# A change to a kernel

A Trainium2 kernel in Tile for eight cores. Each change is traced through the code before it is run; then its result is given, and at the end why.

## The inputs

From the reference program:

~~~python
D_MODEL = 1024
BATCH = 1
SEQ = 512
DEPTH = 2
SSM_EXPAND = 2
SSM_D_INNER = SSM_EXPAND * D_MODEL
SSM_HEAD_DIM = 64
SSM_HEADS = SSM_D_INNER // SSM_HEAD_DIM
SSM_GROUPS = 4
SSM_STATE = 128
SSM_CONV = 4
SSM_CHUNK = 128
SSM_CONV_DIM = SSM_D_INNER + 2 * SSM_GROUPS * SSM_STATE
DIFF_HEADS = 8
DIFF_HEAD_DIM = 64
DIFF_QK_WIDTH = DIFF_HEADS * 2 * DIFF_HEAD_DIM
DIFF_V_WIDTH = DIFF_HEADS * 2 * DIFF_HEAD_DIM
ATTN_BLOCK = 128
ROPE_THETA = 10000.0
D_FF = 4 * D_MODEL
N_ADA = 6
EPS = 1e-5
IN_PROJ_WIDTHS = (SSM_D_INNER, SSM_CONV_DIM, SSM_HEADS, DIFF_QK_WIDTH, DIFF_QK_WIDTH, DIFF_V_WIDTH, D_MODEL, D_MODEL)
IN_PROJ_WIDTH = sum(IN_PROJ_WIDTHS)
kernel_name = "hybrid_ssd_diffattn_gated_block"
_drawn_inputs = setup_float32
def setup_float32(seed: int = 0) -> dict:
    key = jax.random.key(0)
    ks = jax.random.split(key, 32)
    f32 = jnp.float32
    L = DEPTH
    def nrm(k, shape, scale):
        return jax.random.normal(k, shape, f32) * scale
    u_dt = jax.random.uniform(ks[10], (L, SSM_HEADS), f32)
    dt0 = jnp.exp(u_dt * (math.log(0.1) - math.log(0.001)) + math.log(0.001))
    dt_bias = dt0 + jnp.log(-jnp.expm1(-dt0))
    a0 = jax.random.uniform(ks[11], (L, SSM_HEADS), f32, 1.0, 16.0)
    return {
        "x": nrm(ks[0], (BATCH, SEQ, D_MODEL), 1.0),
        "c": nrm(ks[1], (BATCH, D_MODEL), 1.0),
        "w_ada": nrm(ks[2], (L, D_MODEL, N_ADA * D_MODEL), 0.5 * D_MODEL ** -0.5),
        "b_ada": nrm(ks[3], (L, N_ADA * D_MODEL), 0.02),
        "norm1_g": 1.0 + nrm(ks[4], (L, D_MODEL), 0.05),
        "w_in": nrm(ks[5], (L, D_MODEL, IN_PROJ_WIDTH), D_MODEL ** -0.5),
        "conv_w": nrm(ks[6], (L, SSM_CONV, SSM_CONV_DIM), SSM_CONV ** -0.5),
        "conv_b": nrm(ks[7], (L, SSM_CONV_DIM), 0.02),
        "dt_bias": dt_bias,
        "a_log": jnp.log(a0),
        "d_skip": 1.0 + nrm(ks[12], (L, SSM_HEADS), 0.1),
        "ssm_norm_g": 1.0 + nrm(ks[13], (L, SSM_D_INNER), 0.05),
        "lam_q1": nrm(ks[14], (L, DIFF_HEAD_DIM), 0.1),
        "lam_k1": nrm(ks[15], (L, DIFF_HEAD_DIM), 0.1),
        "lam_q2": nrm(ks[16], (L, DIFF_HEAD_DIM), 0.1),
        "lam_k2": nrm(ks[17], (L, DIFF_HEAD_DIM), 0.1),
        "subln_g": 1.0 + nrm(ks[18], (L, 2 * DIFF_HEAD_DIM), 0.05),
        "w_ssm_out": nrm(ks[19], (L, SSM_D_INNER, D_MODEL), SSM_D_INNER ** -0.5),
        "w_attn_out": nrm(ks[20], (L, DIFF_V_WIDTH, D_MODEL), DIFF_V_WIDTH ** -0.5),
        "w_out": nrm(ks[21], (L, D_MODEL, D_MODEL), D_MODEL ** -0.5),
        "norm2_g": 1.0 + nrm(ks[22], (L, D_MODEL), 0.05),
        "w_ff1": nrm(ks[23], (L, D_MODEL, D_FF), D_MODEL ** -0.5),
        "w_ff2": nrm(ks[24], (L, D_FF, D_MODEL), D_FF ** -0.5),
        "final_g": 1.0 + nrm(ks[25], (D_MODEL,), 0.05),
    }
def setup_float32(seed=0):
    import zlib
    import numpy as np
    out = dict(_drawn_inputs(seed))
    spreads = {}
    factors = {'norm1_g': 2.825,
     'conv_b': 8.0,
     'd_skip': 22.428,
     'ssm_norm_g': 4.93,
     'lam_q1': 3.178,
     'lam_k1': 3.831,
     'lam_q2': 3.069,
     'lam_k2': 4.256,
     'subln_g': 6.879}
    for name, (base, spread) in spreads.items():
        noise = np.random.default_rng([zlib.crc32(name.encode()), seed]).standard_normal(out[name].shape)
        drawn = base * np.exp(spread * noise) if base else spread * noise
        out[name] = __import__('jax').numpy.asarray(drawn.astype(out[name].dtype))
    for name, factor in factors.items():
        out[name] = (out[name] * factor).astype(out[name].dtype)
    return out
def setup_inputs():
    return {k: jnp.asarray(v).astype(jnp.bfloat16) for k, v in setup_float32(0).items()}
~~~

## The kernel

This version passes the check below. Parts that the changes do not touch are left out, as marked.

~~~python
import math
import einops
import numpy as np
import ml_dtypes
import concourse.bass as bass
from concourse import mybir
ACT = mybir.ActivationFunctionType
OP = mybir.AluOpType
AX = mybir.AxisListType
BF = mybir.dt.bfloat16
F32 = mybir.dt.float32
F32R = mybir.dt.float32r
GROUPS = [list(range(8))]
DEPTH, D, S = 2, 1024, 512
PIECES = (128, 256, 128)
NH = len(PIECES)
START = [sum(PIECES[:i]) for i in range(NH)]
NCH = [n // 128 for n in PIECES]
EPS = 1e-5
NEG = -1e30
C_Z, C_XBC, C_DT, C_Q, C_K, C_V, C_GS, C_GA = 0, 2048, 5120, 5152, 6176, 7200, 8224, 9248
ALL = ("core_a", "core_b", "hbm")
# ... lines 23 to 38 left out
def lambda_init(l):
    return 0.8 - 0.6 * math.exp(-0.3 * l)
def constants():
# ... lines 42 to 49 left out
    for m in range(128):
        if m % 64 < 32:
            perm[m + 32, m] = -1.0
        else:
            perm[m - 32, m] = 1.0
    mats = np.concatenate([ident, triu, -triu, slow, ones, mask_a, perm, mask_t], axis=1)
    inv = 1.0 / (10000.0 ** (np.arange(0, 64, 2, dtype=np.float32) / 64))
    ang = np.arange(S, dtype=np.float32)[None, :] * inv[:, None]
    cos = np.tile(np.cos(ang), (4, 1))
    sin = np.tile(np.sin(ang), (4, 1))
    return mats.astype(ml_dtypes.bfloat16), np.concatenate([cos, sin], axis=1).astype(np.float32)
OFFSETS = {}
def schedule(g, offsets):
# ... lines 63 to 200 left out
def kernel(tc, ins, outs):
# ... lines 202 to 207 left out
        def __init__(self, tile, idx, ops=()):
            self.tile, self.idx, self.ops = tile, idx, ops
        def __getitem__(self, key):
            key = key if isinstance(key, tuple) else (key,)
            view = tuple(k if isinstance(k, (int, slice)) else slice(None) for k in key)
            return Ref(self.tile, self.idx[view], self.ops + (lambda ap: ap[key],))
        def rearrange(self, pat, **kw):
            return Ref(self.tile, einops.rearrange(self.idx, pat, **kw), self.ops + (lambda ap: ap.rearrange(pat, **kw),))
        def unsqueeze(self, d):
            return Ref(self.tile, np.expand_dims(self.idx, d), self.ops + (lambda ap: ap.unsqueeze(d),))
        def to_broadcast(self, shape):
            return Ref(self.tile, np.broadcast_to(self.idx, shape), self.ops + (lambda ap: ap.to_broadcast(shape),))
        def bitcast(self, dt_):
            return Ref(self.tile, self.idx, self.ops + (lambda ap: ap.bitcast(dt_),))
        def real(self):
            ap = self.tile.real
            for op in self.ops:
                ap = op(ap)
            return ap
        @property
        def n(self):
            return self.idx[0].size
        @property
        def span(self):
            i = self.idx[0]
            return int(i.min()), int(i.max())
    class Buffer:
        def __init__(self, pool, shape, dt_, name, tag):
            self.pool, self.shape, self.dt, self.name, self.tag = pool, list(shape), dt_, name, tag
            self.real, self.users, self.end = None, 0, 0.0
            self.writes, self.reads, self.loads, self.nodes = [], [], [], set()
            self.older, self.at = None, 2.4
            self.idx = np.broadcast_to(np.arange(int(np.prod(shape[1:]))).reshape((1, *shape[1:])), shape)
        def alloc(self):
            self.real = self.pool.raw.tile(self.shape, self.dt, name=self.name, tag=self.tag)
        def __getitem__(self, key):
            return Ref(self, self.idx)[key]
    class Pool:
        def __init__(self, rec, raw, bufs):
            self.rec, self.raw, self.bufs, self.now, self.free = rec, raw, bufs, False, {}
            self.last = {}
        def tile(self, shape, dt_, name, tag=None):
            b = Buffer(self, shape, dt_, name, tag or name)
            if self.now:
                b.alloc()
                b.older = self.last.get(b.tag)
                self.last[b.tag] = b
            else:
                self.free.setdefault(b.tag, [0.0] * self.bufs)
            return b
    class Node:
        def __init__(self, eng, reads, writes, cost, go):
            self.eng, self.reads, self.writes, self.cost, self.gos = eng, list(reads), list(writes), cost, [go]
            self.preds, self.succs, self.allocs, self.lat, self.dma, self.task = {}, [], [], 0.0, 0.0, 0
    LAT = {("PE", "PE"): 0.0, ("PE", "ACT"): 0.2, ("PE", "DVE"): 0.2, ("ACT", "DVE"): 0.15, ("ACT", "PE"): 0.2, ("ACT", "ACT"): 0.15,
           ("DVE", "DVE"): 0.13, ("DVE", "ACT"): 0.13, ("DVE", "PE"): 0.15, ("DVE", "Pool"): 0.25, ("ACT", "Pool"): 0.25,
           ("Pool", "PE"): 0.28, ("Pool", "DVE"): 0.25, ("Pool", "ACT"): 0.25, ("Pool", "Pool"): 0.2}
    class Recorder:
        def __init__(self, tc):
            self.nodes, self.cur, self.bulk, self.tasks = [], None, [], -1
        def task(self, fn, *args):
            self.cur = None
            self.tasks += 1
            fn(*args)
        def load(self, ref):
            ref.tile.loads.append((ref.span, len(self.bulk)))
            self.bulk.append((ref.tile, ref.n * 128 * mybir.dt.size(ref.tile.dt) / 262144))
        def depend(self, node, other, raw):
            if other is not node:
                node.preds[other] = max(node.preds.get(other, 0), raw)
# ... lines 278 to 301 left out
        def add(self, eng, reads, writes, cost, go):
# ... lines 303 to 316 left out
            return node
        def exchange(self, go, mine, every):
            mine, every = [q if isinstance(q, Ref) else q[:] for q in (mine, every)]
            node = self.add("Pool", [mine], [every], 0.25, lambda: go(mine.real(), every.real()))
            size = every.n * 128 * mybir.dt.size(every.tile.dt) / 262144
            node.lat, node.dma = 0.75 + 0.73 * size, max(0.73 * size, 0.02)
            return node
        def store(self, queue, dst, src):
            self.add("SP", [src], [], 0.1, lambda: queue.dma_start(out=dst, in_=src.real())).lat = 2.0
        def graph(self):
            bufs = list({id(q.tile): q.tile for n in self.nodes for q in n.reads + n.writes}.values())
# ... lines 328 to 376 left out
    class Engine:
        RAW = {"DVE": nc.vector, "ACT": nc.scalar, "Pool": nc.gpsimd, "PE": nc.tensor}
        def __init__(self, rec, eng):
            self.rec, self.eng = rec, eng
        def __getattr__(self, op):
            return lambda *a, **k: self.record(op, a, k)
        def record(self, op, a, k):
# ... lines 384 to 404 left out
            elif self.eng == "ACT":
                ptr = any(isinstance(k.get(w), Ref) for w in ("bias", "scale"))
                cost = 0.055 + out_.n * 0.00083 + (0.135 if ptr and len(writes) < 2 else 0.0) + (0.093 if len(writes) > 1 else 0.0)
            else:
                cost = 0.345 + 0.16 * out_.n
            raw = self.RAW[self.eng]
            def go():
                f = lambda q: q.real() if isinstance(q, Ref) else q
                getattr(raw, op)(*[f(q) for q in a], **{n_: f(q) for n_, q in k.items()})
            if op == "memset" and out_.tile.real is not None:
                go()
                return
            self.rec.add(self.eng, reads, writes, cost, go)
    from contextlib import ExitStack
    with ExitStack() as es:
        cp = es.enter_context(tc.sbuf_pool(name="const", bufs=1))
        wp = es.enter_context(tc.sbuf_pool(name="weights", bufs=1))
        tp = es.enter_context(tc.sbuf_pool(name="tmp", bufs=2))
        to = es.enter_context(tc.sbuf_pool(name="once", bufs=1))
        psw = es.enter_context(tc.psum_pool(name="psw", bufs=8))
        rec = Recorder(tc)
        V, A, P, PE = [Engine(rec, e) for e in ("DVE", "ACT", "Pool", "PE")]
        mm = PE.matmul
        cp, wp, tp, to, pmm = [Pool(rec, p, n) for p, n in ((cp, 1), (wp, 1), (tp, 2), (to, 1), (psw, 8))]
        cp.now = wp.now = True
        def pw(shape, dt_, name):
            return pmm.tile(shape, dt_, name=name, tag="mm")
        def hp(shape, dt_, name, h, l=0):
            return cp.tile(shape, dt_, name=f"{name}{h}", tag=f"{name}{h}")
        rowa = cp.tile([32, 128], BF, name="rowa")
        rowb = cp.tile([64, 128], BF, name="rowb")
        NR = [0]
        def row_dma(q, src, n):
            r0 = NR[0]
            NR[0] += n
            q.dma_start(out=rowb.real[r0:r0 + n, :], in_=src)
            return 32 + r0
        bulk = []
        def bulk_dma(out_ap, in_ap):
            d = nc.sync.dma_start(out=out_ap.real(), in_=in_ap)
            if len(bulk) >= 3:
                tc.add_manual_dep(d.ins, bulk[-2].ins.name,
                                  mybir.DependencyInfo(mybir.DependencyClass.Sync, mybir.DependencyReason.DATA), reason="pace")
            bulk.append(d)
            rec.load(out_ap)
        ropet = cp.tile([128, 2, S], F32, name="ropet")
        x_tm = cp.tile([128, 4, 128], BF, name="x_tm")
        nc.sync.dma_start(out=x_tm.real[:], in_=ins["x"][0].rearrange("(c p) d -> p c d", p=128))
        bulk_dma(ropet[:], rdram[:, :].rearrange("p (a s) -> p a s", a=2))
        pid_s = nc.sync.partition_id()
        g_s = pid_s // 2
        cst = [cp.tile([128, n * 128], BF, name=f"cst{i}") for i, n in enumerate((1, 7))]
# ... lines 457 to 460 left out
        nc.scalar.dma_start(out=cst[1].real[:, :], in_=cdram[:, 128:])
        nc.sync.dma_start(out=rowa.real[8:20, :],
                          in_=ins["b_ada"][:, :].flatten().rearrange("(a c) -> a c", c=1024)[:, bass.ds(pid_s * 128, 128)])
        r_c, r_ba, r_n1 = 0, 8, 20
        w_ada = [[wp.tile([128, 8, 128], BF, name=f"w_ada{l}{j}", tag=f"w_ada{j}") for j in range(6)] for l in range(DEPTH)]
        def load_ada(l, js):
            src = ins["w_ada"][l].rearrange("(k p) (j c) -> p k j c", p=128, c=1024)
            for j in js:
                bulk_dma(w_ada[l][j][:], src[:, :, j, bass.ds(pid_s * 128, 128)])
        W = []
        for l in range(DEPTH):
            sizes = dict(k=(8, 128), q=(8, 128), B=(8, 128), C=(8, 128), x=(8, 256), z=(8, 256), v=(8, 132), gs=(8, 128),
                         ga=(8, 128), so=(16, 128), ao=(8, 128), o=(8, 128), f1=(8, 512), f2=(4, 1024))
            W.append({n: wp.tile([128, *s], BF, name=f"w{n}{l}", tag=f"w{n}") for n, s in sizes.items()})
        def load_w(l, names):
            w = W[l]
            wi = ins["w_in"][l].rearrange("(k p) n -> p k n", p=128)
            cols = dict(k=(pid_s * 128 + C_K, 128), q=(pid_s * 128 + C_Q, 128), B=(g_s * 128 + 4096, 128),
                        C=(g_s * 128 + 4608, 128), x=(pid_s * 256 + 2048, 256), z=(pid_s * 256, 256),
                        gs=(pid_s * 128 + C_GS, 128), ga=(pid_s * 128 + C_GA, 128))
            for n in names:
# ... lines 482 to 487 left out
                else:
                    nm = {"so": "w_ssm_out", "ao": "w_attn_out", "o": "w_out", "f1": "w_ff1", "f2": "w_ff2"}[n]
                    src = ins[nm][l].rearrange("(k p) n -> p k n", p=128)
                    nk = src.shape[1]
                    parts = 2 if n in ("so", "f1", "f2") else 1
                    for i in range(parts):
                        ks = slice(i * nk // parts, (i + 1) * nk // parts)
                        bulk_dma(w[n][:, ks, :], src[:, ks, :])
        load_ada(0, (1, 0))
        load_w(0, ("k", "q"))
        dsb = cp.tile([128, 2, 4], BF, name="dsb")
        dtb = cp.tile([128, 2, 4], BF, name="dtb")
        alog = cp.tile([128, 2, 4], BF, name="alog")
# ... lines 501 to 505 left out
        coff = [pid_s * 256, pid_s * 256 + 128, g_s * 128 + 2048, g_s * 128 + 2560]
        r_cw = [row_dma(nc.sync, cw[:, bass.ds(coff[j], 128)], 8) for j in range(4)]
        r_cb = [row_dma(nc.sync, ins["conv_b"][:, bass.ds(coff[j], 128)], 2) for j in range(4)]
        r_n2 = row_dma(nc.gpsimd, ins["norm2_g"][:, :], 2)
        r_fg = row_dma(nc.gpsimd, ins["final_g"][:].unsqueeze(0), 1)
        lamv = cp.tile([128, 4, 2, 64], BF, name="lamv")
        load_w(0, ("v", "x", "B"))
        for i, n in enumerate(("lam_q1", "lam_k1", "lam_q2", "lam_k2")):
            nc.sync.dma_start(out=lamv.real[:, i], in_=ins[n][:, :].partition_broadcast(128))
        load_w(0, ("C", "z", "gs", "ga"))
        load_ada(0, (2, 4, 3, 5))
# ... lines 517 to 524 left out
        ORDER = {mybir.EngineType.PE, mybir.EngineType.Activation, mybir.EngineType.DVE}
# ... lines 526 to 528 left out
        nhalf = cp.tile([128, 4], F32, name="nhalf")
        V.memset(nhalf[:], -0.5)
        onec = cp.tile([128, 1], BF, name="onec")
        V.memset(onec[:], 1.0)
        xpad = [cp.tile([128, 4, 128], BF, name=f"xpad{i}") for i in range(2)]
        hpad = [cp.tile([128, 4, 128], BF, name=f"hpad{i}") for i in range(2)]
        for t in xpad + hpad:
            V.memset(t[:], 0.0)
        qz = [cp.tile([128, S], F32R, name=f"q{i}") for i in range(2)]
        for i in range(2):
            V.memset(qz[i][(1 - i) * 64:(2 - i) * 64, :].bitcast(F32), 0.0)
        kf = cp.tile([128, S], F32R, name="kf")
        vt = cp.tile([128, 4, 128], BF, name="vt")
        cin = [cp.tile([128, S + 4], BF, name=f"cin{j}") for j in range(4)]
        for j in range(4):
            V.memset(cin[j][:, 0:4], 0.0)
        ident_r = cp.tile([128, 128], F32R, name="ident_r")
        perm_r = cp.tile([128, 128], F32R, name="perm_r")
        vc = cp.tile([128, 96], F32, name="vc")
        x = [cp.tile([128, PIECES[h]], F32, name=f"x{h}") for h in range(NH)]
        def col(r):
            return vc[:, r:r + 1]
        cact = cp.tile([128, 8, 2], BF, name="cact")
        cth = cp.tile([128, 8], F32, name="cth")
        ada = [cp.tile([128, 6], F32, name=f"ada{l}") for l in range(DEPTH)]
        sc = [cp.tile([128, 4], F32, name=f"sc{l}") for l in range(DEPTH)]
        def ada_mm(l, j):
            ps = pw([128, 2], F32, "ada_ps")
            for k in range(8):
                mm(ps[:], lhsT=w_ada[l][j][:, k, :], rhs=cact[:, k, :], start=k == 0, stop=k == 7)
            V.tensor_scalar(out=ada[l][:, j:j + 1], in0=ps[:, 0:1], scalar1=col(r_ba + l * 6 + j), scalar2=None, op0=OP.add)
            V.tensor_tensor(out=ada[l][:, j:j + 1], in0=ada[l][:, j:j + 1], in1=ps[:, 1:2], op=OP.add)
            if j in (1, 4):
                V.scalar_tensor_tensor(out=sc[l][:, (j == 4):(j == 4) + 1], in0=ada[l][:, j:j + 1], scalar=1.0,
                                       in1=col((r_n1 if j == 1 else r_n2) + l), op0=OP.add, op1=OP.mult)
            if j == 2:
                V.tensor_scalar(out=sc[l][:, 2:3], in0=ada[l][:, 2:3], scalar1=0.5, scalar2=None, op0=OP.mult)
        TINY = 1.6
        def big(h, n=1):
            return 0.84 + n * 1.46 * PIECES[h] / 256
        def pe(h, t):
            return t * PIECES[h] / 256
        def collect(mine, every, h, kind, **pattern):
            def go(mine_, every_):
                with tc.collective(replica_groups=GROUPS, shared_outs=[every_], sems=1, stream=f"{kind}{h}") as cc:
                    inc = cc.remote_dma_broadcast_einops(every_, mine_, remote_sem=cc.sems[0], **pattern)
                    cc.wait_inc(cc.sems[0], inc, acquire=[every_])
            rec.exchange(go, mine, every)
        def bcast(mine, every, h, kind):
            collect(mine, every, h, kind, repeat="R p f -> S p R f")
        def rsqrt(ss, n, h, dt_=BF):
            nc_ = NCH[h]
            r = tp.tile([128, nc_], F32, name="rs_r", tag=f"rs_r{h}")
            rb = tp.tile([128, nc_], dt_, name="rs_b", tag=f"rs_b{h}" + str(dt_ == BF))
            V.tensor_scalar(out=r[:], in0=ss, scalar1=1.0 / n, scalar2=EPS, op0=OP.mult, op1=OP.add)
            P.tensor_tensor(out=rb[:], in0=r[:], in1=nhalf[:, 0:nc_], op=OP.pow)
            return rb
        def spread(rb, idn, h):
            ps = pw([128, PIECES[h]], F32, "spread")
            for c in range(NCH[h]):
                mm(ps[:, c * 128:(c + 1) * 128], lhsT=rb[:, c:c + 1].to_broadcast([128, 128]), rhs=idn, start=True, stop=True)
            return ps
        def token_sums(tiles, h):
            st = pw([128, NCH[h]], F32, "tsum")
            for c in range(NCH[h]):
                for i, t in enumerate(tiles):
                    mm(st[:, c:c + 1], lhsT=t[:, c * 128:(c + 1) * 128], rhs=onec[:], start=i == 0, stop=i == len(tiles) - 1)
            return st
        def g_sumsq(h, res):
            sq = to.tile([128, PIECES[h]], BF, name="n_sq", tag=f"n_sq{h}")
            A.activation(sq[:], x[h][:], ACT.Square)
            st = token_sums([sq], h)
            mst = hp([128, NCH[h]], F32, "n_mst", h)
            V.tensor_copy(out=mst[:], in_=st[:])
            allst = hp([128, 8, NCH[h]], F32, "n_ast", h)
            bcast(mst, allst, h, "n")
            ss = tp.tile([128, NCH[h]], F32, name="n_ss", tag="n_ss")
            V.tensor_reduce(out=ss[:], in_=allst[:].rearrange("p r s -> p s r"), axis=AX.X, op=OP.add)
            res.append(rsqrt(ss[:], D, h, F32R))
        def g_norm(h, s_col, sh_col, store, done):
            res = []
            g_sumsq(h, res)
            T = PIECES[h]
            rps = spread(res[0], ident_r[:], h)
            t = tp.tile([128, T], F32, name="n_t", tag="n_t")
            V.scalar_tensor_tensor(out=t[:], in0=x[h][:], scalar=s_col, in1=rps[:], op0=OP.mult, op1=OP.mult)
            msg = hp([128, T], BF, "n_msg", h)
            A.activation(msg[:], t[:], ACT.Identity, bias=sh_col)
            hn = hp([128, 8, T], BF, "n_all", h)
            bcast(msg, hn, h, "h")
            store[h] = hn
        cwh = cp.tile([128, 2, 4, 5], F32, name="cwh")
        cp.now = False
        cdg = [cp.tile([128, 20, 128], BF, name=f"cdg{l}", tag="cdg") for l in range(DEPTH)]
        cp.now = True
        aneg = cp.tile([128, 2, 4], F32, name="aneg")
        lamt = cp.tile([128, 2, 2, 64], F32, name="lamt")
        lams = cp.tile([128, 2, 2], F32, name="lams")
        nlam = cp.tile([128, 2], F32, name="nlam")
        slg = cp.tile([128, 2], F32, name="slg")
        ngh = cp.tile([128, 2, 2], F32, name="ngh")
        dsc = cp.tile([128, 2, 2], F32, name="dsc")
        def g_start():
            V.tensor_copy(out=ident_r[:], in_=ident)
            V.tensor_copy(out=perm_r[:], in_=perm)
            for h in range(NH):
                xp = pmm.tile([128, NCH[h], 128], BF, name="xp", tag="mm")
# ... lines 636 to 640 left out
            V.tensor_copy(out=vc[:, 0:22], in_=va_ps[:, 0:22])
            A.activation(cth[:], vc[:, r_c:r_c + 8], ACT.Tanh, scale=0.5)
            V.scalar_tensor_tensor(out=cth[:], in0=cth[:], scalar=1.0, in1=vc[:, r_c:r_c + 8], op0=OP.add, op1=OP.mult)
            V.tensor_scalar(out=cth[:], in0=cth[:], scalar1=0.5, scalar2=None, op0=OP.mult)
# ... lines 645 to 667 left out
        def g_lam():
            for i in range(2):
                V.tensor_tensor(out=lamt[:, i], in0=lamv[:, 2 * i], in1=lamv[:, 2 * i + 1], op=OP.mult)
            V.tensor_reduce(out=lams[:], in_=lamt[:], axis=AX.X, op=OP.add)
            A.activation(lams[:], lams[:], ACT.Exp)
            for l in range(DEPTH):
                V.scalar_tensor_tensor(out=nlam[:, l:l + 1], in0=lams[:, 1, l:l + 1], scalar=-lambda_init(l), in1=lams[:, 0, l:l + 1],
                                       op0=OP.add, op1=OP.subtract)
        def g_ada(l, js):
            for j in js:
                ada_mm(l, j)
        def g_diag1():
            for i in range(20):
                A.activation(cdg[1][:, i, :], ident, ACT.Copy, scale=cwh[:, 1, i // 5, i % 5:i % 5 + 1])
        cp.now = False
        L = [dict(hn={}, gates={}, hst=None, all_t={}, all_s={}, hn2={}, all_m={}, sl={}) for _ in range(DEPTH)]
        def g_inproj(l, h):
            w, st = W[l], L[l]
            hn = st["hn"][h]
            T, nch, t0 = PIECES[h], NCH[h], START[h]
            ts = slice(t0, t0 + T)
            TILE = pe(h, 1.05)
            def fm(wt, c0):
                ps = pmm.tile([128, T], F32, name="mmps", tag="mm")
                for k in range(8):
                    mm(ps[:], lhsT=wt[:, k, c0:c0 + 128], rhs=hn[:, k, :], start=k == 0, stop=k == 7)
                return ps
            def rope_a(nm):
                ps = fm(w[nm], 0)
                raw = tp.tile([128, T], F32R, name="qk_raw", tag=f"qk_raw{h}")
                A.copy(raw[:], ps[:])
                t1 = tp.tile([128, T], F32, name="qk_t1", tag=f"qk_t1{h}")
                V.tensor_tensor(out=t1[:], in0=ps[:], in1=ropet[:, 0, ts], op=OP.mult)
                return raw, t1
            def rope_b(nm, raw, t1):
                rot = pw([128, T], F32, "rot")
                mm(rot[:], lhsT=perm_r[:], rhs=raw[:], start=True, stop=True)
                t2 = tp.tile([128, T], F32, name="qk_t2", tag="qk_t2")
                V.tensor_tensor(out=t2[:], in0=rot[:], in1=ropet[:, 1, ts], op=OP.mult)
                if nm == "k":
                    V.tensor_tensor(out=kf[:, ts], in0=t1[:], in1=t2[:], op=OP.add)
                else:
                    for i in range(2):
                        pr = slice(i * 64, (i + 1) * 64)
                        V.tensor_tensor(out=qz[i][pr, ts], in0=t1[pr, :], in1=t2[pr, :], op=OP.add)
            dtx = tp.tile([128, nch, 4], F32, name="dtx", tag=f"dtx{h}")
            def vdt(c):
                vps = pmm.tile([128, 132], F32, name="vps", tag="mm")
                for k in range(8):
                    mm(vps[:], lhsT=hn[:, k, c * 128:(c + 1) * 128], rhs=w["v"][:, k, :], start=k == 0, stop=k == 7)
                V.tensor_tensor(out=dtx[:, c, :], in0=vps[:, 128:132], in1=dtb[:, l, :], op=OP.add)
                A.copy(vt[:, t0 // 128 + c, :], vps[:, 0:128])
            ka = rope_a("k")
            qa = rope_a("q")
            rope_b("k", *ka)
            vdt(0)
            rope_b("q", *qa)
            if nch > 1:
                vdt(1)
            st["dtx", h] = dtx
            sil = [hp([128, T], BF, f"cv_o{j}", h) for j in range(4)]
            def conv(j):
                cv = pw([128, T], F32, "cv")
                mm(cv[:], lhsT=cdg[l][:, j * 5 + 4, :], rhs=onec[:].to_broadcast([128, T]), start=True, stop=False)
                for t in range(4):
                    mm(cv[:], lhsT=cdg[l][:, j * 5 + t, :], rhs=cin[j][:, 1 + t + t0:1 + t + t0 + T], start=False, stop=t == 3)
                th = tp.tile([128, T], F32, name="cv_th", tag="cv_th")
                A.activation(th[:], cv[:], ACT.Tanh)
                V.scalar_tensor_tensor(out=sil[j][:], in0=th[:], scalar=1.0, in1=cv[:], op0=OP.add, op1=OP.mult)
            jobs = (("x", 0), ("x", 128), ("B", 0), ("C", 0))
            for j, (nm, c0) in enumerate(jobs):
                ps = fm(w[nm], c0)
                A.copy(cin[j][:, 4 + t0:4 + t0 + T], ps[:])
                if j > 0:
                    conv(j - 1)
            zgt = hp([128, 2, T], BF, "zg", h)
            for j in range(2):
                ps = fm(w["z"], j * 128)
                th = tp.tile([128, T], F32, name="z_th", tag="z_th")
                A.activation(th[:], ps[:], ACT.Tanh, scale=0.5)
                V.scalar_tensor_tensor(out=zgt[:, j, :], in0=th[:], scalar=1.0, in1=ps[:], op0=OP.add, op1=OP.mult)
                if j == 0:
                    conv(3)
            st["sl"][h] = sil, zgt
            gt = []
            for j, nm in enumerate(("gs", "ga")):
                ps = fm(w[nm], 0)
                g = hp([128, T], BF, f"gate{j}", h)
                A.activation(g[:], ps[:], ACT.Tanh, scale=0.5)
                gt.append(g)
            st["gates"][h] = gt
        def g_dt(l, h):
            st = L[l]
            nch = NCH[h]
            dtx = st["dtx", h]
            dty = tp.tile([128, nch, 4], F32, name="dty", tag=f"dty{h}")
            dtw = tp.tile([128, nch, 4], F32, name="dtw", tag=f"dtw{h}")
            dte = tp.tile([128, nch, 4], F32, name="dte", tag=f"dte{h}")
            dt = hp([128, nch, 4], F32, "dt", h)
            V.scalar_tensor_tensor(out=dty[:], in0=dtx[:], scalar=-1.0, in1=dtx[:], op0=OP.mult, op1=OP.max)
            A.activation(dty[:], dty[:], ACT.Exp, scale=-1.0)
            V.tensor_scalar(out=dtw[:], in0=dty[:], scalar1=-0.3069, scalar2=1.0, op0=OP.mult, op1=OP.add)
            V.tensor_tensor(out=dtw[:], in0=dtw[:], in1=dty[:], op=OP.mult)
            for _ in range(2):
                A.activation(dte[:], dtw[:], ACT.Exp, scale=-1.0)
                V.scalar_tensor_tensor(out=dte[:], in0=dty[:], scalar=1.0, in1=dte[:], op0=OP.add, op1=OP.mult)
                V.scalar_tensor_tensor(out=dtw[:], in0=dte[:], scalar=-1.0, in1=dtw[:], op0=OP.add, op1=OP.add)
            V.scalar_tensor_tensor(out=dt[:], in0=dtx[:], scalar=0.0, in1=dtw[:], op0=OP.max, op1=OP.add)
            abf = hp([128, nch, 4], BF, "abf", h)
            V.tensor_tensor(out=abf[:], in0=dt[:], in1=aneg[:, l, :].unsqueeze(1).to_broadcast([128, nch, 4]), op=OP.mult)
            n4 = nch * 4
            exps = pw([128, 2 * n4], F32, "exps")
            mm(exps[:, 0:n4], lhsT=slow, rhs=abf[:].rearrange("p c h -> p (c h)"), start=True, stop=True)
            mm(exps[:, n4:2 * n4], lhsT=ones, rhs=abf[:].rearrange("p c h -> p (c h)"), start=True, stop=True)
            ex = hp([128, 2, nch, 4], F32, "ex", h)
            A.activation(ex[:], exps[:].rearrange("p (e c h) -> p e c h", e=2, c=nch), ACT.Exp)
            w2 = hp([128, nch, 4], F32, "w2", h)
            V.tensor_tensor(out=w2[:], in0=dt[:], in1=ex[:, 0], op=OP.mult)
            st["dt", h] = dt, abf, ex, w2
        def g_attn(l, h):
            T, nch = PIECES[h], NCH[h]
            smax = START[h] + T
            msg_t = hp([128, T], BF, "msg_t", h)
            osb = to.tile([128, T], BF, name="osb", tag=f"osb{h}")
            osq = to.tile([128, T], BF, name="osq", tag=f"osq{h}")
            blocks = []
            for c in range(nch):
                b = START[h] // 128 + c
                n = 128 * (b + 1)
                qs = slice(b * 128, (b + 1) * 128)
                nb = tp.tile([128, 2], F32, name="a_nb", tag=f"a_nb{h}")
                sm_ = tp.tile([128, 2], F32, name="a_sm", tag=f"a_sm{h}")
                Pt = []
                for i in range(2):
                    sp = pw([128, S], F32, "s_ps")
                    mm(sp[:, 0:n], lhsT=qz[i][:, qs], rhs=kf[:, 0:n], start=True, stop=False)
                    mm(sp[:, n - 128:n], lhsT=ident, rhs=mask_a, start=False, stop=True)
                    V.tensor_reduce(out=nb[:, i:i + 1], in_=sp[:, 0:n], axis=AX.X, op=OP.max)
                    V.tensor_scalar(out=nb[:, i:i + 1], in0=nb[:, i:i + 1], scalar1=-0.125, scalar2=None, op0=OP.mult)
                    pt = (tp if nch > 1 else to).tile([128, smax], BF, name="p_t", tag=f"p_t{i}{h}")
                    A.activation(pt[:, 0:n], sp[:, 0:n], ACT.Exp, scale=0.125, bias=nb[:, i:i + 1], accum_out=sm_[:, i:i + 1])
                    Pt.append(pt)
                blocks.append((b, n, sm_, Pt))
            dgs = []
            for c, (b, n, sm_, Pt) in enumerate(blocks):
                rs = tp.tile([128, 2], F32, name="a_rs", tag=f"a_rs{h}")
                V.reciprocal(out=rs[:], in_=sm_[:])
                V.tensor_scalar(out=rs[:, 1:2], in0=rs[:, 1:2], scalar1=nlam[:, l:l + 1], scalar2=None, op0=OP.mult)
                dg = []
                for i in range(2):
                    d = (tp if nch > 1 else to).tile([128, 128], BF, name="a_dg", tag=f"a_dg{i}{h}")
                    V.tensor_scalar(out=d[:], in0=ident, scalar1=rs[:, i:i + 1], scalar2=None, op0=OP.mult)
                    dg.append(d)
                dgs.append(dg)
            atss = []
            for c, (b, n, sm_, Pt) in enumerate(blocks):
                at = pw([128, S], F32, "at_ps")
                for kb in range(b + 1):
                    ks = slice(kb * 128, (kb + 1) * 128)
                    for i in range(2):
                        mm(at[:, ks], lhsT=Pt[i][:, ks], rhs=dgs[c][i][:], start=i == 0, stop=i == 1)
                ats = (tp if nch > 1 else to).tile([128, smax], BF, name="ats", tag=f"ats{h}")
                A.copy(ats[:, 0:n], at[:, 0:n])
                atss.append(ats)
            for c, (b, n, sm_, Pt) in enumerate(blocks):
                op_ = pw([128, 128], F32, "o_ps")
                for kb in range(b + 1):
                    mm(op_[:], lhsT=vt[:, kb, :], rhs=atss[c][:, kb * 128:(kb + 1) * 128], start=kb == 0, stop=kb == b)
                cs = slice(c * 128, (c + 1) * 128)
                A.activation(osq[:, cs], op_[:], ACT.Square)
                V.tensor_scalar(out=osb[:, cs], in0=op_[:], scalar1=slg[:, l:l + 1], scalar2=None, op0=OP.mult)
            ost = token_sums([osq], h)
            rb = rsqrt(ost[:], 128, h)
            orp = spread(rb, ident, h)
            V.tensor_tensor(out=msg_t[:], in0=osb[:], in1=orp[:], op=OP.mult)
            L[l]["all_t"][h] = hp([128, 8, T], BF, "all_t", h)
            bcast(msg_t, L[l]["all_t"][h], h, "t")
        def g_ssd(l, h):
            st = L[l]
            T, nch = PIECES[h], NCH[h]
            (xs0, xs1, Bf, Cf), zgt = st["sl"][h]
            dt, abf, ex, w2 = st["dt", h]
            yz = hp([128, 2, T], BF, "yz", h)
            ysq = to.tile([128, 2, T], BF, name="ysq", tag=f"ysq{h}")
            for c in range(nch):
                ci = START[h] // 128 + c
                cs = slice(c * 128, (c + 1) * 128)
                xpd, hpd = xpad[ci % 2], hpad[ci % 2]
                hst = st["hst"]
                sg = pw([128, 4, 128], F32, "seg")
                mm(sg[:], lhsT=ident, rhs=mask_t.unsqueeze(1).to_broadcast([128, 4, 128]), start=True, stop=False)
                mm(sg[:], lhsT=ntriu, rhs=abf[:, c, :].unsqueeze(2).to_broadcast([128, 4, 128]), start=False, stop=False)
                for hh in range(4):
                    mm(sg[:, hh, :], lhsT=abf[:, c, hh:hh + 1].to_broadcast([128, 128]), rhs=triu, start=False, stop=hh == 3)
                dec = to.tile([128, 4, 128], BF, name="dec", tag=f"dec{h % 2}")
                A.activation(dec[:], sg[:], ACT.Exp)
                cbp = pw([128, 128], F32, "cb_ps")
                mm(cbp[:], lhsT=Bf[:, cs], rhs=Cf[:, cs], start=True, stop=True)
                cbs = to.tile([128, 128], BF, name="cbs", tag=f"cbs{h % 2}")
                A.copy(cbs[:], cbp[:])
                xtp = pw([128, 4, 64], BF, "xt_ps")
                for j, xs in enumerate((xs0, xs1)):
                    PE.transpose(xtp[:, 2 * j:2 * j + 2, :].rearrange("p h e -> p (h e)"), xs[:, cs], ident)
                xtp4 = xtp[:].rearrange("p (j i) e -> p j i e", j=2)
                xpd4 = xpd[:].rearrange("p (j i) e -> p j i e", j=2)
                dtj = dt[:, c, :].rearrange("p (j i) -> p j i", j=2)
                for i in range(2):
                    V.tensor_tensor(out=xpd4[:, :, i, i * 64:(i + 1) * 64], in0=xtp4[:, :, i, :],
                                    in1=dtj[:, :, i].unsqueeze(2).to_broadcast([128, 2, 64]), op=OP.mult)
                if ci < 3:
                    xw = to.tile([128, 4, 64], BF, name="xw", tag=f"xw{h % 2}")
                    V.tensor_tensor(out=xw[:], in0=xtp[:], in1=w2[:, c, :].unsqueeze(2).to_broadcast([128, 4, 64]), op=OP.mult)
                    btp = pw([128, 128], BF, "bt_ps")
                    PE.transpose(btp[:], Bf[:, cs], ident)
                    bts = to.tile([128, 128], BF, name="bts", tag=f"bts{h % 2}")
                    A.copy(bts[:], btp[:])
                if ci > 0:
                    ea = pw([128, 4, 128], F32, "ea")
                    for hh in range(4):
                        mm(ea[:, hh, :], lhsT=abf[:, c, hh:hh + 1].to_broadcast([128, 128]), rhs=triu, start=True, stop=True)
                    ce = to.tile([128, 4, 128], BF, name="ce", tag=f"ce{h % 2}")
                    A.activation(ce[:], ea[:], ACT.Exp)
                    hp4 = hpd[:].rearrange("p (j i) e -> p j i e", j=2)
                    h4 = hst[:].rearrange("p (j i) e -> p j i e", j=2)
                    for i in range(2):
                        A.copy(hp4[:, :, i, i * 64:(i + 1) * 64], h4[:, :, i, :])
                V.tensor_tensor(out=dec[:], in0=dec[:], in1=cbs[:].unsqueeze(1).to_broadcast([128, 4, 128]), op=OP.mult)
                if ci < 3:
                    stp = pw([128, 4, 64], F32, "st_ps")
                    mm(stp[:].rearrange("p h e -> p (h e)"), lhsT=bts[:], rhs=xw[:].rearrange("p h e -> p (h e)"), start=True, stop=True)
                    nh_ = tp.tile([128, 4, 64], F32, name="hst", tag="hst")
                    if hst is None:
                        V.tensor_copy(out=nh_[:], in_=stp[:])
                    else:
                        V.tensor_tensor(out=nh_[:], in0=hst[:], in1=ex[:, 1, c, :].unsqueeze(2).to_broadcast([128, 4, 64]), op=OP.mult)
                        V.tensor_tensor(out=nh_[:], in0=nh_[:], in1=stp[:], op=OP.add)
                    st["hst"] = nh_
                if ci > 0:
                    V.tensor_tensor(out=ce[:], in0=ce[:], in1=Cf[:, cs].unsqueeze(1).to_broadcast([128, 4, 128]), op=OP.mult)
                for j, xs in enumerate((xs0, xs1)):
                    yp = pw([128, 128], F32, "y_ps")
                    seq = [(xpd[:, 2 * j + i, :], dec[:, 2 * j + i, :]) for i in range(2)]
                    if ci > 0:
                        seq += [(hpd[:, 2 * j + i, :], ce[:, 2 * j + i, :]) for i in range(2)]
                    for n_, (lh, rh) in enumerate(seq):
                        mm(yp[:], lhsT=lh, rhs=rh, start=n_ == 0, stop=n_ == len(seq) - 1)
                    yt = tp.tile([128, 128], BF, name="yt", tag="yt")
                    V.scalar_tensor_tensor(out=yt[:], in0=xs[:, cs], scalar=dsc[:, l, j:j + 1], in1=yp[:], op0=OP.mult, op1=OP.add)
                    V.tensor_tensor(out=yz[:, j, cs], in0=yt[:], in1=zgt[:, j, cs], op=OP.mult)
            A.activation(ysq[:], yz[:], ACT.Square)
            yst = token_sums([ysq[:, 0, :], ysq[:, 1, :]], h)
            mst = hp([128, nch], F32, "y_mst", h)
            V.tensor_copy(out=mst[:], in_=yst[:])
            allst = hp([128, 8, nch], F32, "y_ast", h)
            bcast(mst, allst, h, "y")
            ss = tp.tile([128, nch], F32, name="y_ss", tag="y_ss")
            V.tensor_reduce(out=ss[:], in_=allst[:, bass.ds(g_v * 2, 2), :].rearrange("p r s -> p s r"), axis=AX.X, op=OP.add)
            rb = rsqrt(ss[:], 4 * 512, h)
            rps = spread(rb, ident, h)
            ms = hp([128, 2, T], BF, "msg_s", h)
            for j in range(2):
                V.scalar_tensor_tensor(out=ms[:, j, :], in0=yz[:, j, :], scalar=ngh[:, l, j:j + 1], in1=rps[:], op0=OP.mult, op1=OP.mult)
            st["all_s"][h] = hp([128, 8, 2 * T], BF, "all_s", h)
            bcast(ms[:].rearrange("p j t -> p (j t)"), st["all_s"][h], h, "s")
        def g_out(l, h):
            T = PIECES[h]
            w, st = W[l], L[l]
            all_s, all_t = st["all_s"][h], st["all_t"][h]
            pa = pmm.tile([128, T], F32, name="pa", tag="mm")
            for k in range(8):
                mm(pa[:], lhsT=w["ao"][:, k, :], rhs=all_t[:, k, :], start=k == 0, stop=k == 7)
            m1 = to.tile([128, T], F32, name="m1", tag=f"m1{h}")
            V.scalar_tensor_tensor(out=m1[:], in0=st["gates"][h][1][:], scalar=1.0, in1=pa[:], op0=OP.add, op1=OP.mult)
            pp = pmm.tile([128, T], F32, name="pp", tag="mm")
            for k in range(16):
                mm(pp[:], lhsT=w["so"][:, k, :], rhs=all_s[:, k // 2, (k % 2) * T:(k % 2 + 1) * T], start=k == 0, stop=k == 15)
            m2 = to.tile([128, T], F32, name="m2", tag=f"m2{h}")
            V.scalar_tensor_tensor(out=m2[:], in0=st["gates"][h][0][:], scalar=1.0, in1=pp[:], op0=OP.add, op1=OP.mult)
            mg = hp([128, T], BF, "msg_m", h)
            V.tensor_tensor(out=mg[:], in0=m1[:], in1=m2[:], op=OP.add)
            st["all_m"][h] = hp([128, 8, T], BF, "n_all", h)
            bcast(mg, st["all_m"][h], h, "m")
            po = pmm.tile([128, T], F32, name="po", tag="mm")
            for k in range(8):
                mm(po[:], lhsT=w["o"][:, k, :], rhs=st["all_m"][h][:, k, :], start=k == 0, stop=k == 7)
            V.scalar_tensor_tensor(out=x[h][:], in0=po[:], scalar=sc[l][:, 2:3], in1=x[h][:], op0=OP.mult, op1=OP.add)
            g_norm(h, sc[l][:, 1:2], ada[l][:, 3:4], st["hn2"], f"hn2{l}{h}")
        def g_ff(l, h):
            T = PIECES[h]
            w, hn2 = W[l], L[l]["hn2"][h]
            u = hp([128, 4, T], BF, "u", h)
            for m in range(4):
                ps = pmm.tile([128, T], F32, name="ff1", tag="mm")
                for k in range(8):
                    mm(ps[:], lhsT=w["f1"][:, k, m * 128:(m + 1) * 128], rhs=hn2[:, k, :], start=k == 0, stop=k == 7)
                ur = tp.tile([128, T], BF, name="ur", tag="ur")
                A.activation(ur[:], ps[:], ACT.Relu)
                V.tensor_tensor(out=u[:, m, :], in0=ur[:], in1=ur[:], op=OP.mult)
            mf = hp([128, 8, T], BF, "msg_f", h)
            for m2_ in range(4):
                ps = pmm.tile([128, 2, T], F32, name="ff2", tag="mm")
                for e in range(2):
                    m = 2 * m2_ + e
                    for k in range(4):
                        mm(ps[:, e, :], lhsT=w["f2"][:, k, m * 128:(m + 1) * 128], rhs=u[:, k, :], start=k == 0, stop=k == 3)
                if m2_ % 2:
                    A.copy(mf[:, 2 * m2_:2 * m2_ + 2, :], ps[:])
                else:
                    V.tensor_copy(out=mf[:, 2 * m2_:2 * m2_ + 2, :], in_=ps[:])
            parts = hp([128, 8, T], BF, "all_t", h)
            collect(mf, parts, h, "f", rearrange="R P S F -> S P R F")
            L[l]["red", h] = parts
        def g_res(l, h):
            T = PIECES[h]
            rp = pmm.tile([128, T], F32, name="red", tag="mm")
            for k in range(8):
                mm(rp[:], lhsT=ident, rhs=L[l]["red", h][:, k, :], start=k == 0, stop=k == 7)
            V.scalar_tensor_tensor(out=x[h][:], in0=rp[:], scalar=ada[l][:, 5:6], in1=x[h][:], op0=OP.mult, op1=OP.add)
            if l + 1 < DEPTH:
                g_norm(h, sc[l + 1][:, 0:1], ada[l + 1][:, 0:1], L[l + 1]["hn"], f"hn{l + 1}{h}")
            else:
                g_final(h)
        def g_final(h):
            T, nch = PIECES[h], NCH[h]
            xg = tp.tile([128, T], BF, name="f_xg", tag="f_xg")
            V.tensor_scalar(out=xg[:], in0=x[h][:], scalar1=col(r_fg), scalar2=None, op0=OP.mult)
            fp = pw([128, nch, 128], BF, "f_ps")
            for c in range(nch):
                PE.transpose(fp[:, c, :], xg[:, c * 128:(c + 1) * 128], ident)
            msg = hp([128, T], BF, "n_msg", h)
            V.tensor_copy(out=msg[:], in_=fp[:].rearrange("p c f -> p (c f)"))
            res = []
            g_sumsq(h, res)
            every = hp([128, 8, T], BF, "n_all", h)
            bcast(msg, every, h, "h")
            r = res[0]
            for c in range(nch):
                o = hp([128, 8, 128], BF, f"f_o{c}", 0)
                src = every[:, :, c * 128:(c + 1) * 128]
                if c == 0:
                    V.tensor_scalar(out=o[:], in0=src, scalar1=r[:, c:c + 1].bitcast(F32), scalar2=None, op0=OP.mult)
                else:
                    A.activation(o[:], src, ACT.Copy, scale=r[:, c:c + 1].bitcast(F32))
                t0 = START[h] + c * 128
                rec.store(nc.sync if c == 0 else nc.scalar, out[0, t0:t0 + 128, :], o[:].rearrange("p r f -> p (r f)"))
        task = rec.task
        task(g_start)
        for h in range(NH):
            task(g_norm, h, sc[0][:, 0:1], ada[0][:, 0:1], L[0]["hn"], "")
        task(g_params)
        task(g_lam)
        task(g_ada, 0, (2, 4, 3, 5))
        task(g_ada, 1, (1, 0, 2, 4, 3, 5))
        for l in range(DEPTH):
            if l:
                task(g_diag1)
            for h in range(NH):
                task(g_inproj, l, h)
                task(g_dt, l, h)
                task(g_attn, l, h)
                task(g_ssd, l, h)
                task(g_out, l, h)
                task(g_ff, l, h)
                task(g_res, l, h)
        rec.emit()
~~~

## The check

Each version is built for the chip and then run in the instruction-level simulator with its race detector on. The run must end, and the outputs must be finite and agree with the reference within bounds. A version can fail by a data race, a semaphore race, a deadlock, NaN or inf, wrong values, a read of memory that it has not written, or a refusal by the build. The simulator fills memory that was never written with NaN and refuses most reads of bytes that still belong to an earlier tile. Tile gives a tile its slot at its first write; tiles of one tag take their slots in the order in which the code first writes them, while other ready work may be reordered; a deadlock over slots is found when the kernel is built.

## Change 1, to the kernel above

~~~diff
--- before.py
+++ after.py
@@ -994,22 +994,26 @@
             fp = pw([128, nch, 128], BF, "f_ps")
             for c in range(nch):
                 PE.transpose(fp[:, c, :], xg[:, c * 128:(c + 1) * 128], ident)
-            msg = hp([128, T], BF, "n_msg", h)
-            V.tensor_copy(out=msg[:], in_=fp[:].rearrange("p c f -> p (c f)"))
-            res = []
-            g_sumsq(h, res)
-            every = hp([128, 8, T], BF, "n_all", h)
+            sq = to.tile([128, T], BF, name="n_sq", tag=f"n_sq{h}")
+            A.activation(sq[:], x[h][:], ACT.Square)
+            st = token_sums([sq], h)
+            msg = hp([128, T + 2 * nch], BF, "n_msg", h)
+            V.tensor_copy(out=msg[:, 0:T], in_=fp[:].rearrange("p c f -> p (c f)"))
+            V.tensor_copy(out=msg[:, T:T + 2 * nch].bitcast(F32), in_=st[:])
+            every = hp([128, 8, T + 2 * nch], BF, "n_all", h)
             bcast(msg, every, h, "h")
-            r = res[0]
+            ss = tp.tile([128, nch], F32, name="n_ss", tag="n_ss")
+            V.tensor_reduce(out=ss[:], in_=every[:, :, T:T + 2 * nch].bitcast(F32).rearrange("p r s -> p s r"), axis=AX.X, op=OP.add)
+            r = rsqrt(ss[:], D, h, F32R)
+            o = hp([128, nch, 8, 128], BF, "msg_f", h)
             for c in range(nch):
-                o = hp([128, 8, 128], BF, f"f_o{c}", 0)
                 src = every[:, :, c * 128:(c + 1) * 128]
                 if c == 0:
-                    V.tensor_scalar(out=o[:], in0=src, scalar1=r[:, c:c + 1].bitcast(F32), scalar2=None, op0=OP.mult)
+                    V.tensor_scalar(out=o[:, c], in0=src, scalar1=r[:, c:c + 1].bitcast(F32), scalar2=None, op0=OP.mult)
                 else:
-                    A.activation(o[:], src, ACT.Copy, scale=r[:, c:c + 1].bitcast(F32))
+                    A.activation(o[:, c], src, ACT.Copy, scale=r[:, c:c + 1].bitcast(F32))
                 t0 = START[h] + c * 128
-                rec.store(nc.sync if c == 0 else nc.scalar, out[0, t0:t0 + 128, :], o[:].rearrange("p r f -> p (r f)"))
+                rec.store(nc.sync if c == 0 else nc.scalar, out[0, t0:t0 + 128, :], o[:, c].rearrange("p r f -> p (r f)"))
         task = rec.task
         task(g_start)
         for h in range(NH):
~~~

### Trace

1. The diff, in order.
   - `g_sumsq(h, res)` leaves `g_final`. Its square and `token_sums` are inlined, with `sq` on tag `n_sq{h}` of pool `to` and `st` on PSUM tag `mm`.
   - `msg` on `n_msg{h}` grows from `[128, T]` to `[128, T + 2 * nch]` BF, and a second copy writes `st` into its tail through `bitcast(F32)`.
   - `every` on `n_all{h}` grows likewise. The separate "n" exchange of `mst` and `allst` disappears from `g_final`.
   - `ss` on `n_ss` and `r = rsqrt(...)` now come from the tail of `every`.
   - `o` moves from `f_o{c}0`, one tile per chunk, to one tile `[128, nch, 8, 128]` on `msg_f{h}`. The scale instructions and stores index `o[:, c]`.

2. Who writes `sq` and `st`? `A.activation(sq[:], x[h][:], ACT.Square)` writes all T columns from this core's 128 features. `token_sums([sq], h)` then does one matmul per chunk, with `sq[:, c*128:(c+1)*128]` stationary and `onec` moving, `start` and `stop` both true. So `st[:, c]` holds, on partition p, the partial sum of token p of chunk c.
   - For h=1, c=0 starts a group and c=1 starts another in the same bank. The second `start` clears only written-bits, as the Trainium skill's PSUM page says, and column 0 keeps its data because nothing accumulates there again.
   - Both columns are therefore valid when they are copied.

3. Is the tail write legal and complete? `msg[:, T:T + 2 * nch].bitcast(F32)` for h=0 covers bf16 columns 128 and 129, bytes 256 to 259. As F32 that is `[128, 1]`, matching `st[:]`.
   - For h=1 it covers columns 256 to 259, bytes 512 to 519, as F32 `[128, 2]`.
   - h=2 repeats h=0.
   - Starts 256 and 512 are multiples of 4, which meets the operand-alignment rule of the Trainium skill's SBUF page.
   - The copy is VectorE, from PSUM F32 to SBUF F32, with no rounding.
   - Columns 0 to T-1 come from `V.tensor_copy(out=msg[:, 0:T], ...)`, with `fp` of nch*128 = T elements.
   - The two writes tile the whole buffer, so the broadcast reads no unwritten byte.

4. Does the recorder see the tail write as part of `msg`? `bitcast` returns `Ref(self.tile, self.idx, ...)` with the index array unchanged, so its span is T to T+2*nch-1 in bf16 elements, the tile's own units. The exchange takes `q[:]`, span 0 to T+2*nch-1. Both copies overlap it and belong to the same tile. The dependency code itself (`add`, `track`) is left out, but the spans handed to it are right. At emission the real views go to the framework, which tracks accesses to the tile.

5. Does the exchange still match? `bcast` uses `repeat="R p f -> S p R f"`, with f = T + 2*nch on both sides: 130 and `[128, 8, 130]` for h=0; 260 and `[128, 8, 260]` for h=1. The row is 260 or 520 bytes.
   - `inc` is returned by the call and given to `cc.wait_inc(cc.sems[0], inc, acquire=[every_])`, so no hand-written count goes stale.
   - The removed "n" exchange took its own semaphore and wait along with `allst`. Nothing in `g_final` reads `allst` any more, so no wait is lost for a remaining reader.
   - The stream is still `h{h}`, with the same number of uses as before.

6. Is the read of the tail right? `every[:, :, T:T + 2 * nch].bitcast(F32)` for h=0 starts at byte 256 of rank 0; rank stride is 260 bytes, which is 65 F32. Rank 7 starts at 7*260+256 = 2076, divisible by 4. For h=1 the stride is 520 bytes, 130 F32, and rank 7 starts at 4152.
   - Converted strides are whole, and the last dimension is contiguous, of 2 or 4 bf16.
   - The view is `[128, 8, nch]`; `"p r s -> p s r"` gives `[128, nch, 8]`; axis X sums the eight ranks into `ss` `[128, nch]`, F32.
   - On the recorder's side the index is `[128, 8, 2*nch]`, which the same pattern accepts without sizes.

7. Could the float bits suffer as bf16? The exchange has bf16 on both sides, so no cast is requested and the halves travel as bits. Some low halves, read as bf16, are NaN patterns. Only the reduce uses these columns, and it sees them as F32. The scale instructions read `every[:, :, c * 128:(c + 1) * 128]`, ending at T, so no arithmetic meets a half. Whether a transfer itself is screened for such patterns no printed line decides; this stays as residual risk.

8. Is the norm unchanged? `rsqrt(ss[:], D, h, F32R)` is the call `g_sumsq` made, with ss summed over 8 ranks of 128 features, D = 1024. `r` is `[128, nch]`, token on partition, read through `bitcast(F32)` of equal size. `msg` holds tokens on partitions after the transposes, so scale and data agree.

9. Does `o` in `msg_f{h}` fit, and is the slot free? `mf` is `[128, 8, T]`: 2048 bytes for T=128, 4096 for T=256. `o` is nch*8*128*2 bytes, which is 2048 or 4096.
   - The last holder is layer 1's `mf`, read by the "f" exchange. Its result `parts` feeds `g_res`, and hence x and `g_final`.
   - The first write of `o` needs `every`, which needs this core's x. No instruction that frees `mf` depends on `o`, so there is no cycle.
   - The release waits on the exchange's accesses to `mf`, as it did between layer 0 and layer 1.
   - Nothing takes the slot after `o`, so the stores have a stable source.

10. Do the shared tags hold up? `n_all{h}` is held in turn by layer 1's `all_m`, `hn2`, then `every`; `g_ff` reads `hn2` before `g_res`. `n_msg{h}` is last held by `g_norm`'s message, sent before `hn2` exists. A tag is sized to its largest tile, and `n_ss` already mixes widths of 1 and 2.
   - Growth is 128 bytes in `n_all`, little in `n_msg`; the two `f_o` tags give back 4096 bytes. Space shrinks.

11. Are indices of `o` sound? `o[:, c]` is `[128, 8, 128]`, matching `src`, and its rearrangement to 1024 contiguous columns matches `out[0, t0:t0+128, :]`. For h=1, c=1: t0 = 128+128 = 256, written by ScalarE and stored on its queue. c=0 and c=1 touch disjoint halves of `o`.

12. PSUM: `fp` may be live together with `st`, two of eight slots, each released by its own copy into `msg`. Neither copy waits on a later tile of tag `mm`.

13. Weighing: no step found a fault in order, space, values or slots. The riskiest new access is the F32 read of the tail of `every`, closed by `cc.wait_inc(..., acquire=[every_])` and by the whole, aligned strides of step 6. What remains open is the builder's handling of a width-changing `bitcast` and the screening named in step 7. The forecast is that this version will pass.

Verdict before the run: it passes the check (chance of passing: 77 in 100).

### Result

The version produced NaN or inf.

~~~text
concourse.bass_interp.WorkerFailure: Worker process crashed during simulation: 3 (exit code 1), 5 (exit code 1), 6 (exit code 1), 7 (exit code 1), 8 (exit code 1)
Worker 3 raised bass_rust.NonfiniteError: n_msg1_4002 has 1 nan elements, 0.0030048076923076925%
(The other workers' errors are in this exception's `raised`, and on stderr.)
~~~

## Trying a fix

Step 7 left this open: 1 NaN being 0.0030048% means 33280 = 128*260 elements, all of `n_msg1` read as bf16, so a low half of a sum was screened. The repair must type the transfer F32; declaring `msg` and `every` F32 serves this, since bf16 pairs stay finite as F32.

~~~diff
--- before.py
+++ after.py
@@ -998,15 +998,15 @@
             A.activation(sq[:], x[h][:], ACT.Square)
             st = token_sums([sq], h)
-            msg = hp([128, T + 2 * nch], BF, "n_msg", h)
-            V.tensor_copy(out=msg[:, 0:T], in_=fp[:].rearrange("p c f -> p (c f)"))
-            V.tensor_copy(out=msg[:, T:T + 2 * nch].bitcast(F32), in_=st[:])
-            every = hp([128, 8, T + 2 * nch], BF, "n_all", h)
+            msg = hp([128, T // 2 + nch], F32, "n_msg", h)
+            V.tensor_copy(out=msg[:, 0:T // 2].bitcast(BF), in_=fp[:].rearrange("p c f -> p (c f)"))
+            V.tensor_copy(out=msg[:, T // 2:T // 2 + nch], in_=st[:])
+            every = hp([128, 8, T // 2 + nch], F32, "n_all", h)
             bcast(msg, every, h, "h")
             ss = tp.tile([128, nch], F32, name="n_ss", tag="n_ss")
-            V.tensor_reduce(out=ss[:], in_=every[:, :, T:T + 2 * nch].bitcast(F32).rearrange("p r s -> p s r"), axis=AX.X, op=OP.add)
+            V.tensor_reduce(out=ss[:], in_=every[:, :, T // 2:T // 2 + nch].rearrange("p r s -> p s r"), axis=AX.X, op=OP.add)
             r = rsqrt(ss[:], D, h, F32R)
             o = hp([128, nch, 8, 128], BF, "msg_f", h)
             for c in range(nch):
-                src = every[:, :, c * 128:(c + 1) * 128]
+                src = every[:, :, c * 64:(c + 1) * 64].bitcast(BF)
                 if c == 0:
                     V.tensor_scalar(out=o[:, c], in0=src, scalar1=r[:, c:c + 1].bitcast(F32), scalar2=None, op0=OP.mult)
~~~

The exchange now reads and writes F32. A pair of finite bf16 values has a finite exponent as F32, and the sums are finite, so no pattern in it is NaN. Bytes, offsets and space totals stay the same: 260 or 520 bytes a row. The new risk is the narrowing `bitcast(BF)` on the sliced three-dimensional view and the recorder's halved index, whose spans still cover the right bytes. These weigh little. Chance of passing: 85 in 100.

The patched version passed the check.

The run bears out that an F32 `msg` and `every` pass; it does not separate the two declarations, and the patched version was not run on a chip. The patch only quiets the check: the same bytes travel as before, and the merged exchange is kept whole. "The repair must type the transfer F32" says too much, since sums split into bf16 parts would also be screened as finite values.

## Why change 1 failed

The message reports one NaN in `n_msg1`, counted over its bf16 elements, and the same bytes passed when the tiles were declared F32, so the NaN was the low half of a finite sum. The test goes by the dtype of the view through which an operand is read, and the exchange reads `msg` with no bitcast, so that view is bf16. The bits of a finite F32 value are sure to pass such a screen where it reads them as F32 or as a dtype without NaN or inf, but not where it reads them as bf16. Before the change `mst` carried the sums in an F32 tile of its own, and `msg` held bf16 data alone.

On a chip only the checker objects: the broadcast moves bytes between equal dtypes, and the reduce reads the tail as F32.

The trace in hindsight. Step 7 reached the deciding place and turned away. It wrote that "Some low halves, read as bf16, are NaN patterns", then that "no arithmetic meets a half", and left the screening as "residual risk". The forecast then rested on the unchecked assumption that only arithmetic on a value counts. The check as stated lists NaN or inf among the failures without limiting it to the outputs, and `bcast(msg, every, h, "h")` reads the whole of `hp([128, T + 2 * nch], BF, "n_msg", h)` with no bitcast, so those bytes are read as bf16.

A count would have shown that, if the message is screened as bf16, a NaN somewhere is close to certain. A low half is a bf16 NaN in 254 of its 65536 patterns, about 1 in 258. The three pieces carry 512 sums per core, so uniform bits would leave one core without a NaN roughly one time in seven, and all eight cores together almost never. Step 13 then listed the screening as open, but ranked the F32 read of the tail of `every` as the riskiest access and still forecast a pass.

Step 3's "with no rounding" is true of the F32 copy, but it is exactly why arbitrary low bits survive.

To carry over. When F32 values are packed into a bf16 tile through `bitcast`, check how the low halves read in the dtype of every view through which they are read, which is the tile's declared dtype where the read takes no bitcast, and how many there are. Finite bf16 pairs read as F32 stay finite; the reverse does not hold.
